# A change to a kernel

A Trainium2 kernel in raw Bass. Each change is traced through the code before it is run; then its result is given, and at the end why.

## The inputs

From the reference program:

~~~python
D_MODEL = 2048
BATCH = 1
SEQ = 256
DEPTH = 2
CHUNK = 64
Q_BLOCK = 128
NORM_EPS = 1e-6
A_HEADS = 8
A_HEAD_DIM = 128
IDX_HEADS = 16
IDX_DIM = 64
TOPK_MAX = 256
POOL_WINDOWS = (2, 4, 8, 16)
POOL_GROUP = 256
POOL_WIDTH = POOL_GROUP * len(POOL_WINDOWS)
C_HEADS = 8
Q_LORA = 512
KV_LORA = 256
QK_NOPE = 128
QK_ROPE = 64
V_HEAD = 128
ROPE_THETA = 10000.0
LRU_WIDTH = 1024
LRU_BLOCKS = 8
LRU_CONV = 4
LRU_C = 8.0
D_FF = 4096
FFN_CONV = 3
A_WIDTH = A_HEADS * A_HEAD_DIM
AB_IN = 3 * A_WIDTH + IDX_HEADS * IDX_DIM + IDX_DIM + IDX_HEADS + POOL_WIDTH
AB_OUT = A_WIDTH + POOL_WIDTH
CD_IN = Q_LORA + KV_LORA + QK_ROPE + 2 * LRU_WIDTH
CD_OUT = C_HEADS * V_HEAD + LRU_WIDTH
N_EVEN = (DEPTH + 1) // 2
N_ODD = DEPTH // 2
D_MIX = D_MODEL
N_GROUPS = 4
GROUP_W = D_MIX // N_GROUPS
HEAD_DIM = 128
N_HEADS = GROUP_W // HEAD_DIM
DIFF_QK_DIM = HEAD_DIM // 2
MOBA_BLOCK = 256
MOBA_TOPK = 3
MOBA_Q_CHUNK = 64
GLA_DK = HEAD_DIM // 2
GLA_DV = HEAD_DIM
GLA_RANK = 16
def setup_inputs(seed=0):
    out = dict(first_inputs(seed))
    for name, value in second_inputs(seed + 1).items():
        if name != "x":
            out[name + "_2"] = value
    return out
def setup_inputs(seed=0):
    import zlib
    import numpy as np
    out = dict(_drawn_inputs(seed))
    spreads = {}
    factors = {'q_norm_g': 4.454,
     'kv_norm_g': 3.309,
     'lru_ba': 5.176,
     'norm_g_2': 4.965,
     'fox_fb_2': 64.0,
     'diff_lam_2': 8.0,
     'diff_norm_g_2': 8.0,
     'gla_ba_2': 7.293,
     'gla_norm_g_2': 8.0,
     'final_norm_g_2': 7.681}
    for name, (base, spread) in spreads.items():
        noise = np.random.default_rng([zlib.crc32(name.encode()), seed]).standard_normal(out[name].shape)
        drawn = base * np.exp(spread * noise) if base else spread * noise
        out[name] = jnp.asarray(drawn.astype(out[name].dtype))
    for name, factor in factors.items():
        out[name] = (out[name] * factor).astype(out[name].dtype)
    return out
~~~

## The kernel

This version passes the check below. Parts that the changes do not touch are left out, as marked.

~~~python
import concourse.bass as bass
from concourse import mybir
from contextlib import ExitStack
import numpy as np
P = 128
T = 256
KT = 16
D_MODEL = KT * P
UB = 8
RAW = 4
SPLIT = 4
BANKS = 4
# ... lines 13 to 21 left out
TAB = [("ident", 128), ("ones", 256), ("chunk", 256), ("causal", 256), ("diff_cos", 256), ("diff_sin", 256),
# ... lines 23 to 33 left out
AB_POOL, AB_SEL, AB_ACC, AB_KI = 42, 58, 60, 62
CD_CQ, CD_CKV, CD_KR, CD_XL, CD_YG = 0, 4, 6, 8, 16
CD_GR, CD_A, CD_SQ = 0, 8, (24, 60)
CD_NHI, CD_NLO, CD_QN, CD_QR, CD_KN, CD_V = 16, 22, 28, 36, 40, 48
CD_KRZ, CD_COS, CD_SIN = 56, 58, 59
Z_MISC, Z_GQ, Z_GK, Z_FQ, Z_FK, Z_DQ, Z_DK, Z_MQ, Z_MK, Z_G, Z_V = 0, 1, 3, 5, 9, 13, 17, 21, 25, 29, 45
# ... lines 40 to 58 left out
def program(nc, xT, pos, w, vec, tab, out, n_units):
# ... lines 60 to 62 left out
    with ctx:
        def sb(name, shape, dt=f32):
            return ctx.enter_context(nc.sbuf_tensor(name, shape, dt))
        with nc.sbuf_tensor("BIGR", [P, 64, T], f32r) as BIGR:
# ... lines 67 to 82 left out
        BANK = [ctx.enter_context(nc.psum_tensor(f"BANK{b}", [P, 512], f32)) for b in range(8)]
        sems = {}
        def sem(name):
            if name not in sems:
                sems[name] = ctx.enter_context(nc.semaphore(name))
            return sems[name]
# ... lines 89 to 92 left out
        ident, ones = tcol("ident", P), tcol("ones", P)
        def step_no(counts, name, n=1):
            counts[name] = counts.get(name, 0) + n
            return counts[name]
        class Run:
            def __init__(self, n, blocks, form, src, kind, dst=0, last=False, wide=False):
                self.n, self.blocks, self.form, self.src, self.wide = n, blocks, form, src, wide
# ... lines 100 to 102 left out
        FFN = {l: [Run(64, KT, "f", "H", "ffn", l, wide=True), Run(16, FF_T, "f", "HID", "m", wide=True)] for l in (0, 1)}
# ... lines 104 to 109 left out
        RUN_PROJ, RUN_VALUES = Run(29, KT, "f", "H", "f", Z_MISC, wide=True), Run(16, KT, "q", "H", "q", Z_V)
        RUN_GATES, RUN_GATES_2 = Run(8, KT, "f", "H", "f", Z_G, wide=True), Run(8, KT, "f", "H", "f", Z_G + 8)
        RUN_ADD = Run(16, KT, "f", "MIXED", "add", wide=True)
        RUN_END = Run(16, KT, "f", "MIXED", "add", last=True, wide=True)
# ... lines 114 to 153 left out
        def big(k, lo=0, hi=T):
            return BIG[:, k, lo:hi]
# ... lines 156 to 194 left out
        def head_small(what, h, at, n=1):
            return small(SM + 12 * (h % 2) + {"negmax": 0, "sums": 4, "recips": 8}[what] + at, n)
# ... lines 197 to 201 left out
        RS_COL, ROOT_1, EPS_COL, NEG_LAM, LAM_E, TOP8, LRU_C, FOX_F, SM = 0, 8, 9, 12, 14, 16, 24, 32, 40
        def small(at, n=1):
            return SMALL[:, at:at + n]
        class Short:
            def __init__(self, n, blocks, form, hi, lo):
                self.n, self.blocks, self.form, self.hi, self.lo = n, blocks, form, hi, lo
# ... lines 208 to 223 left out
        Q_RUN = Short(12, 4, "f", lambda m, k: BIGR[:, CD_NHI + k, :], lambda m, k: BIGR[:, CD_NLO + k, :])
        KN_RUN = Short(8, 2, "f", lambda m, k: BIGR[:, CD_NHI + 4 + k, :], lambda m, k: BIGR[:, CD_NLO + 4 + k, :])
        KV_RUN = Short(8, 2, "v", KN_RUN.hi, KN_RUN.lo)
# ... lines 227 to 232 left out
        GROUPS = ("gla", "fox", "diff", "moba")
        GROUP_OUT = {"gla": Z_GQ, "fox": Z_FQ, "diff": Z_DQ, "moba": Z_MQ}
        GATES = (("gla", 0, 4), ("fox", 0, 4), ("diff", 0, 4), ("moba", 0, 2), ("moba", 2, 4))
# ... lines 236 to 238 left out
        def gate_out(n):
            group, lo, hi = GATES[n]
            return slice(GROUP_OUT[group] + lo, GROUP_OUT[group] + hi)
        def gate_z(n):
            group, lo, hi = GATES[n]
            at = Z_G + 4 * GROUPS.index(group)
            return slice(at + lo, at + hi)
# ... lines 246 to 250 left out
        def mixed_halves(k):
            hi, lo = GROUP_OUT[GROUPS[k // 4]] + k % 4, Z_G + k
            return BIGR[:, hi:lo + 1:lo - hi, :]
# ... lines 254 to 304 left out
        second = sum(r.n for r in (*FFN[0], RUN_C, RUN_X, Q_RUN, KN_RUN, KV_RUN, LRU_RUN, RUN_Y, RUN_LRU, FIRST_HEADS, LAST_HEADS))
# ... lines 306 to 322 left out
        def begin(c, units, outputs):
            at = c.get("unit", 0), c.get("output", 0)
            c["unit"], c["output"] = at[0] + units, at[1] + outputs
            return at
        def least(i):
            return i if isinstance(i, int) else 1
# ... lines 329 to 346 left out
        def _(pe):
            c = {}
            mm = nc.tensor.matmul
            def high_part(bank, s, kk, hi, lo, start):
                mm(bank[:, 0:T], WHI[s][:, kk, :], hi, start=start, stop=False)
# ... lines 352 to 354 left out
            def low_part(bank, s, kk, hi, stop):
                return mm(bank[:, 0:T], WLO[s][:, kk, :], hi, start=False, stop=stop)
            def high_tokens(pair, n, s, kk, hi, lo, start):
                for t in (0, 1):
                    for x in (hi, lo):
                        mm(pair[t][:, 0:n * P], x[:, t * P:(t + 1) * P],
                           WHI[s][:, kk:kk + n, :].rearrange("p a b -> p (a b)"), start=start and x is hi, stop=False)
            def low_tokens(pair, n, s, kk, hi, stop):
                for t in (0, 1):
                    last = mm(pair[t][:, 0:n * P], hi[:, t * P:(t + 1) * P],
                              WLO[s][:, kk:kk + n, :].rearrange("p a b -> p (a b)"), start=False, stop=stop)
                return last
            def occupy(bank, n):
                for _ in range(n):
                    mm(bank[:, 0:T], ident, tcol("ones", T), start=True, stop=True)
# ... lines 370 to 372 left out
                    pe.wait_ge(sem("bank_free"), o0 + 4 * (quad - 1) if quad else o0 - 2)
# ... lines 374 to 385 left out
            def lead(r, u0, o0):
                banks = lead_banks(o0)
                pe.wait_ge(sem("bank_free"), o0)
                if u0:
                    occupy(banks[0], 2)
                    spread(BANK[o0 % BANKS])
                    occupy(banks[0], 5)
                if u0:
                    lead_pair(r, u0 % SPLIT, banks, u0)
                for h in range(1 if u0 else 0, UB):
                    pe.wait_ge(sem("hi_done"), u0 + h + 1)
                    for kk in (0, 1):
                        k = 2 * h + kk
                        pe.wait_ge(sem("normed_lo"), c["normed"] + k + 1)
                        for o in range(BANKS):
                            if r.wide:
# ... lines 402 to 417 left out
                else:
                    pe.wait_ge(sem("ones"), 16)
# ... lines 420 to 422 left out
            def lead_pair(r, s, banks, u0):
                lows = slice(T, 2 * T) if r.wide else slice(0, T)
                pe.wait_ge(sem("hi_done"), u0 + 1)
                pe.wait_ge(sem("lo_done"), u0 + 1)
                for k in (0, 1):
# ... lines 428 to 432 left out
                    pe.wait_ge(sem("normed_lo"), c["normed"] + k + 1)
# ... lines 434 to 439 left out
                pe.wait_ge(sem("bank_free"), o0)
# ... lines 441 to 455 left out
            def pair_sums(p):
# ... lines 457 to 459 left out
                last = mm(BANK[7][:, 0:T], ones, TM[:, 2 * p % 8, :], start=p == 0, stop=p == UB - 1)
                last.then_inc(sem("sq_read" if p < UB - 1 else "summed"), 1)
            def sums():
                pe.wait_ge(sem("sq_added"), added_until(step_no(c, "added")))
                mm(BANK[7][:, 0:T], ones, TM[:, 4, :], start=True, stop=False)
                pe.wait_ge(sem("sq_done"), 16 * step_no(c, "event"))
                mm(BANK[7][:, 0:T], ones, TM[:, 3, :], start=False, stop=True).then_inc(sem("summed"), 1)
            def sums_by_token():
# ... lines 468 to 472 left out
                for t in (0, 1):
                    mm(at(t), tokens_of(4, t), ones[:, 0:1], start=t == 0, stop=False)
                for k in range(ADDED[n - 1], 16):
                    pe.wait_ge(sem("sq_done"), done - 15 + k)
                    for t in (0, 1):
                        last = mm(at(t), tokens_of(k % 4, t), ones[:, 0:1], start=False, stop=k == 15 and t == 1)
                last.then_inc(sem("summed"), 1)
            def spread(bank):
                pe.wait_ge(sem("factors"), step_no(c, "factors"))
                for t in (0, 1):
                    last = mm(bank[:, t * P:(t + 1) * P], small(RECIP_COL + t).broadcast_to([P, P]), ident,
                              start=True, stop=True)
                last.then_inc(sem("spread"), 1)
            def columns():
                c["columns"] = False
                pe.wait_ge(sem("rs_done"), c["rs_done"])
                for t in (0, 1):
                    last = mm(BANK[7][:, T + t:T + t + 1], RS[0:1, t * P:(t + 1) * P], ones[0:1, 0:1], start=True, stop=True)
                last.then_inc(sem("rs_turned"), 1)
            def run(r, beside=None, l=0):
                if r.form == "q":
                    return run_q(r)
                u0, o0 = begin(c, r.units, r.n)
                led = BANKS if c.get("lead") else 0
                upo = r.blocks // UB
                src = {"H": lambda k: (HHI[:, k, :], HLO[:, k, :]), "HEADS": lambda k: (HHI[:, k, :], HLO[:, k, :]),
                       "MIXED": mixed, "POOLED": pooled, "LRU": lru_halves,
                       "HID": lambda k: (BIGR[:, k, :], BIGR[:, FF_T + k, :])}[r.src]
                halves = {"H": lambda k: H[:, :, k, :], "MIXED": lambda k: mixed_halves(k),
                          "HID": lambda k: BIGR[:, :, :].rearrange("p (n k) t -> p n k t", n=2)[:, :, k, :]}
                if r.src == "HID":
                    hid = step_no(c, "hid", FF_T) - FF_T
                if led:
                    c["lead"] = False
                    lead(r, u0, o0)
                if r is RUN_LRU:
                    lead_lru(u0, o0)
                    led = BANKS
                def step(i, j):
                    o = i * BANKS + (o0 + j)
                    if r in (RUN_POOLED, RUN_GATES) and isinstance(i, int) and i == 0:
                        pe.wait_ge(sem("bank_free"), o0 - 4 if j < 2 else o0 + 1)
                    elif not isinstance(i, int) or o >= BANKS and not (led and r is not RUN_LRU and i == 1 and j < BANKS - 1):
# ... lines 516 to 522 stand in the diff
                        for kk in range(UB):
                            k = h * UB + kk
                            if c.get("normed") is not None and isinstance(i, int) and i == 0 and j == 0:
                                pe.wait_ge(sem("normed_lo"), c["normed"] + k + 1)
                            if r.src == "HID" and isinstance(i, int) and i == 0 and j == 0:
                                pe.wait_ge(sem("hid_lo"), hid + k + 1)
                            if r.src == "MIXED" and isinstance(i, int) and i == 0 and j == 0 and k in MIXED_STARTS:
                                pe.wait_ge(sem("mixed_lo"), step_no(c, "mixed"))
                            if r.src == "POOLED" and isinstance(i, int) and i == 0 and j == 0:
                                pe.wait_ge(sem("pool_lo"), k + 1)
                            if r.src == "HEADS" and isinstance(i, int) and i == 0 and j == 0:
                                pe.wait_ge(sem("p_head_lo"), k + 1)
                            if r.wide:
                                last = high_wide(BANK[(o0 + j) % BANKS], at % SPLIT, kk, halves[r.src](k), k == 0,
                                                 low_first and k == r.blocks - 1)
                            else:
                                high_part(BANK[(o0 + j) % BANKS], at % SPLIT, kk, *src(k), k == 0)
                        if not low_first:
                            pe.wait_ge(sem("lo_done"), i * (BANKS * upo) + (at + 1))
                        for kk in () if low_first else range(UB):
                            k = h * UB + kk
                            last = low_part(BANK[(o0 + j) % BANKS], at % SPLIT, kk, src(k)[0], k == r.blocks - 1)
                        last.then_inc(sem("unit_used"), 1)
                        tick(c)
                    if isinstance(i, int) and i == 0 and j == 0:
                        if c.get("scale"):
                            sums()
                            step_no(c, "rs_done")
                            c["scale"] = False
                        c["normed"] = None
                    if c.get("columns") and i * BANKS + j == led + 1:
                        columns()
                groups(pe, c, r, step, beside and beside(l, o0), led)
# ... lines 556 to 562 stand in the diff
                    b0 = (m - 1) * r.blocks if r.form == "v" else m * r.blocks
                    s, at = (u0 + b0 // UB) % SPLIT, b0 % UB
                    pair = [BANK[(o0 + m - 1 + t) % BANKS] for t in (0, 1)]
                    bank = BANK[(o0 + m) % BANKS]
                    if at == 0:
                        pe.wait_ge(sem("hi_done"), u0 + b0 // UB + 1)
                    for k in range(r.blocks):
                        if ready and m == 0:
                            ready(k)
                        if r.form == "v":
                            high_tokens(pair, 2, s, at + 2 * k, r.hi(m, k), r.lo(m, k), k == 0)
                        else:
# ... lines 575 to 580 stand in the diff
                        else:
                            last = low_part(bank, s, at + k, r.hi(m, k), k == r.blocks - 1)
                    if r.ends_unit(m):
                        last.then_inc(sem("unit_used"), 1)
                        tick(c)
                    else:
                        last.then_inc(sem("short_out"), 2 if r.form == "v" else 1)
            def new_tiles():
                c["normed"] = c.get("norm_tiles", 0)
                c["norm_tiles"] = c["normed"] + KT
            def first_norm():
                new_tiles()
                c["lead"], c["columns"] = True, True
            def post_norm(name, l, pre, pl):
                sums_by_token()
                new_tiles()
                c["lead"], c["columns"] = True, pre == "norm2"
            def index():
                c["side"] = later(2, scores(c["output"]))
            def scores(o0):
                pe.wait_ge(sem("bank_free"), o0)
                for t in (0, 1):
                    last = mm(BANK[4][:, 16 * t:16 * t + 16], BIG[64:80, AB_MISC, t * P:(t + 1) * P], ident[64:80, 64:80],
                              start=True, stop=True)
                last.then_inc(sem("index_weights"), 1)
                yield
                yield
                for n in range(32):
                    t, h = divmod(n, 16)
# ... lines 610 to 614 left out
                    mm(BANK[4 + n % 4][:, 0:P * (t + 1)], big(AB_QI + h // 2, t * P, (t + 1) * P),
                       big(AB_KI + h % 2, 0, P * (t + 1)), start=True, stop=True).then_inc(sem("logit"), 1)
                    if n % 4 == 3:
                        yield from rest(2)
            def rope(tiles):
                for n, (k, rot, _, _) in enumerate(tiles):
                    g = step_no(c, "rope") - 1
                    if n:
                        pe.wait_ge(sem("rope_read"), g)
                    mm(BANK[5][:, 0:T], tcol(rot, P), big(k), start=True, stop=True)\
                        .then_inc(sem("rope_done"), 1)
                    yield
                pe.wait_ge(sem("rope_read"), c["rope"])
            def mla_norm():
                for n in (4, 2):
                    for k in range(n):
                        pe.wait_ge(sem("squared"), step_no(c, "squared"))
                        mm(BANK[7][:, 0:T], ones, TM[:, k, :], start=k == 0, stop=k == n - 1).then_inc(sem("summed"), 1)
                        if k % 2:
                            yield
                    yield from rest(9)
            def rope_mla(o0):
                pe.wait_ge(sem("bank_free"), o0 + RUN_C.n)
                yield from rope(MLA_ROPE[:1])
                yield from rest(5)
                pe.wait_ge(sem("bank_free"), o0 + RUN_C.n + RUN_X.n + Q_RUN.n)
                yield from rope(MLA_ROPE[1:])
            def mixer_cd():
                o0 = c["output"]
                k0 = o0 + RUN_C.n + RUN_X.n + Q_RUN.n + KN_RUN.n
# ... lines 645 to 655 stand in the diff
            def log_gates(l):
                pe.wait_ge(sem("forget_sum"), l + 1)
                for t in (0, 1):
                    last = mm(BANK[6][:, 4 * t:4 * t + 4], TM[32:36, 1, t * P:(t + 1) * P], ident[32:36, 32:36],
                              start=True, stop=True)
                last.then_inc(sem("forget_cols"), 1)
                yield
                for h in range(4):
                    if h == 1:
                        pe.wait_ge(sem("forget_taken"), l + 1)
                    if h >= 2:
                        pe.wait_ge(sem("fox_bias"), 4 * l + h - 1)
                    mm(BANK[7 - h % 2][:, 0:T], TB[32:36, TO["head_row"] + h * P:TO["head_row"] + (h + 1) * P],
                       TM[32:36, 1, :], start=True, stop=True).then_inc(sem("forget_rows"), 1)
                    yield
                pe.wait_ge(sem("fox_bias"), 4 * l + 4)
                pe.wait_ge(sem("lam_products"), l + 1)
                mm(BANK[6][:, 0:2], ones[0:64, :], SMALL[0:64, LAM_E:LAM_E + 2], start=True, stop=True)\
                    .then_inc(sem("lam_summed"), 1)
                yield
            def head_norm(squares, banks):
                n = step_no(c, "head_norm")
                pe.wait_ge(sem("head_squared"), n)
                for half, bank in enumerate(banks):
                    if half and banks[0] is bank:
                        yield
                        pe.wait_ge(sem("head_mean"), 2 * n - 1)
                    mm(bank[:, :], ones, squares[:, 2 * half:2 * half + 2, :].rearrange("p a b -> p (a b)"),
                       start=True, stop=True).then_inc(sem("head_summed"), 1)
                    yield
            def gla_levels(l, o0):
                pe.wait_ge(sem("bank_free"), o0 + 5)
# ... lines 688 to 722 left out
                pe.wait_ge(sem("bank_free"), v0 + 8)
# ... lines 724 to 736 left out
                pe.wait_ge(sem("bank_free"), p0)
# ... lines 738 to 751 left out
                            pe.wait_ge(sem("bank_free"), v0 + h)
# ... lines 753 to 784 left out
            def attend():
                o0 = c["output"]
                c["side"] = later(10, heads("dsa", 0, o0, o0 + 4))
            def hybrid(l):
                o0 = c["output"]
# ... lines 790 to 794 left out
            def finish():
                sums_by_token()
                spread(BANK[c["output"] % BANKS])
            nothing = lambda *a, **k: None
            head_ready = lambda at: lambda k: pe.wait_ge(sem("p_head_lo"), HEADS_AB + at + k + 1)
            schedule(Engine(
                first_norm=first_norm, run=run, index=index, windows=nothing,
                pool=lambda: (pe.wait_ge(sem("pooled"), 1), short(POOL_RUN)), attend=attend,
                attended=lambda: drain_side(c), post_norm=post_norm, mixer_cd=mixer_cd, queries=queries, lru=lru,
                first_heads=lambda: short(FIRST_HEADS, head_ready(0)),
                last_heads=lambda: short(LAST_HEADS, head_ready(4)),
                hybrid=hybrid, last_gate=lambda l: drain_side(c), finish=finish))
        @block.scalar
        def _(act):
            c = {}
            A = nc.scalar.activation
            def high(at, i, per):
                if isinstance(i, int) and i * per + at >= n_units:
# ... lines 813 to 826 left out
            def table_of_roots():
                A(small(ROOT_1), ones[:, 0:1], ACT.Sqrt)
            def halve(k, name, l):
                A(HHI[:, k, :], X[:, k, :], ACT.Identity, scale=vcol(name, KT * l + k)).then_inc(sem("normed_hi"), 1)
            def first_norm():
                for quarter in range(4):
# ... lines 833 to 836 left out
                    if quarter == 1:
                        act.dma_start(TB[:, :TO["chunk"]], tab[:, :TO["chunk"]]).then_inc(sem("ones"), 16)
                act.wait_ge(sem("eps_set"), 1)
                c["lead"], c["scale"] = ("mix_pre", 0), True
            def root(width, sums=1):
                act.wait_ge(sem("summed"), step_no(c, "summed", sums))
                A(TM[:, 11, :], BANK[7][:, 0:T], ACT.Sqrt, scale=1.0 / width, bias=small(EPS_COL)).then_inc(sem("root"), 1)
# ... lines 844 to 893 left out
                    A(M[:, o, :], bank[:, 0:T], ACT.Copy).then_inc(sem("bank_free"), 1)
                high(u0 + SPLIT + 3, 0, 0)
                tick(c)
            def run(r, beside=None, l=0):
# ... lines 898 to 916 left out
                def step(i, j):
                    bank = BANK[(o0 + j) % BANKS]
                    taps_led = led and r.kind == "ffn" and isinstance(i, int) and (i, j) == (1, 0)
                    ends = r.tail and isinstance(i, int) and i * BANKS + j == r.n - 1
# ... lines 921 to 924 left out
                    if isinstance(i, int) and i == 0 and j == 0:
# ... lines 926 to 934 left out
                        A(M[:, i * BANKS + j, :], bank[:, 0:T], ACT.Copy).then_inc(sem("bank_free"), 1)
                    elif r.kind == "v" and j % 2:
                        for t in (0, 1):
                            A(tokens(r.dst, r.n)[:, t, bass.ds(i * (BANKS * P) + (j - 1) * P, 2 * P)],
                              BANK[(o0 + j - 1 + t) % BANKS][:, 0:T], ACT.Identity, scale=small(RS_COL + t))\
                                .then_inc(sem("bank_free"), 1)
                    elif r.kind == "q" and j == 3:
                        for t, b in enumerate(quad_banks(o0, i)):
                            A(tokens(r.dst, r.n)[:, t, i * 4 * P:(i + 1) * 4 * P], b[:, :], ACT.Identity,
                              scale=small(RS_COL + t))\
                                .then_inc(sem("bank_free"), 2)
                    elif r.kind in ("m", "add"):
                        if not isinstance(i, int) or i:
                            act.wait_ge(sem("sq_added"), i * BANKS + (e + j - 3))
                        act.wait_ge(sem("bank_free"), i * BANKS + (o0 + j + 1))
# ... lines 950 to 962 left out
                def tap(i, j):
                    act.wait_ge(sem("y_scaled"), i * BANKS + (2 * p0 + j + 1))
                    if j % 2 == 0 and least(i) * 2 + p0 + j // 2 >= 2:
                        act.wait_ge(sem("gated"), i * 2 + (p0 + j // 2 - 1))
                    A(TM[:, j % BANKS, :], TM[:, 8 + j % BANKS, :], ACT.Identity, scale=vcol("ffn_w", i * BANKS + (192 * r.dst + 128 + j)),
                      bias=vcol("ffn_b", i * BANKS + (64 * r.dst + j))).then_inc(sem("tap"), 1)
                def gelu(i, j):
                    pair = i * 2 + (p0 + j // 2)
                    act.wait_ge(sem("conv"), i * (2 * BANKS) + 2 * (2 * p0 + j + 1))
                    if least(i) * 2 + p0 + j // 2 >= 2:
                        act.wait_ge(sem("gated"), pair - 1)
# ... lines 974 to 983 left out
            def short(r, leave=None, early=False):
                u0, o0 = begin(c, r.n * r.blocks // UB, r.n)
                for m in range(r.n):
                    if leave and not early:
                        short_wait(act, c, r, u0, m)
                        leave(m, BANK[(o0 + m) % BANKS])
                    elif not early:
                        short_wait(act, c, r, u0, m)
                    elif not r.ends_unit(m):
                        step_no(c, "short_out")
                    if early and m == r.n - 1:
                        leave(m, BANK[(o0 + m) % BANKS])
                    if m == r.last(m) and r.ends_unit(m):
                        high(u0 + SPLIT + ((m + 1) * r.blocks // UB - 1), 0, 0)
                        tick(c)
                    if early and m < r.n - 1:
                        leave(m, BANK[(o0 + m) % BANKS])
            def root_by_token():
                act.wait_ge(sem("summed"), step_no(c, "summed"))
                A(small(ROOT_COL, 2), BANK[7][:, T:T + 2], ACT.Sqrt, scale=1.0 / D_MODEL, bias=small(EPS_COL))\
# ... lines 1004 to 1007 left out
            def index():
                c["side"] = later(1, scores(c["output"]))
            def scores(o0):
                act.wait_ge(sem("bank_free"), o0)
# ... lines 1012 to 1022 left out
            def pool():
                o0 = c["output"]
                def leave(m, bank):
                    act.wait_ge(sem("bank_free"), o0 + m + 1)
                    A(BIGR[:, AB_U + m, :], M[:, 8 + m, :], ACT.Copy).then_inc(sem("pool_hi"), 1)
                short(POOL_RUN, leave)
            def constants():
                act.dma_start(big(60).bitcast(i32), pos).then_inc(sem("positions"), 16)
                yield
                act.wait_ge(sem("lru_abs"), 1)
                A(small(SM + 8, 8), small(SM, 8), ACT.Exp, scale=-1.0).then_inc(sem("lru_exp"), 1)
                yield from rest(12)
                act.wait_ge(sem("angles"), 1)
                A(big(CD_SIN), big(CD_SIN), ACT.Sin).then_inc(sem("sines"), 1)
                A(big(CD_COS), big(CD_COS), ACT.Sin).then_inc(sem("sines"), 1)
            def mla_norm(o0):
                n0 = 0
                for n, width in ((4, 512), (2, 256)):
                    act.wait_ge(sem("bank_free"), o0 + n0 + n)
                    for k in range(n):
                        A(TM[:, k, :], big(CD_CQ + n0 + k), ACT.Square).then_inc(sem("squared"), 1)
                        if k % 2:
                            yield
                    yield from rest(2)
                    root(width, n)
                    yield from rest(3)
                    for k in range(n):
                        act.wait_ge(sem("normed"), step_no(c, "normed"))
                        A(BIGR[:, CD_NHI + n0 + k, :], TM[:, 4 + k, :], ACT.Copy).then_inc(sem("normed_hi"), 1)
                        yield
                    n0 += n
            def conv():
                for n in range(8):
                    act.wait_ge(sem("conv_done"), n + 1)
                    A(BIGR[:, CD_XL + n, :], M[:, n, :], ACT.Copy).then_inc(sem("conv_hi"), 1)
                    if n % 2:
                        yield from rest(4)
            def queries():
# ... lines 1061 to 1066 stand in the diff
            def lru():
                def leave(m, bank):
                    if m < 8:
                        A(big(CD_GR + m), bank[:, 0:T], ACT.Sigmoid, bias=vcol("lru_ba", m)).then_inc(sem("bank_free"), 1)
                        return
                    if m >= 12:
                        act.wait_ge(sem("lru_in"), m - 11)
                    A(TM[:, m % 4, :], bank[:, 0:T], ACT.Sigmoid, bias=vcol("lru_bx", m - 8)).then_inc(sem("bank_free"), 1)
                short(LRU_RUN, leave)
            def states():
                act.wait_ge(sem("lru_scale"), 1)
                for f, to in ((ACT.Exp, lambda n: big(CD_A + n)), (ACT.Tanh, lambda n: M[:, 8 + n, :])):
                    for n in range(8):
                        A(to(n), big(CD_GR + n), f, scale=small(LRU_C + n)).then_inc(sem("lru_a"), 1)
                        if n % 4 == 3:
                            yield
                yield
                for half in (0, 4):
                    act.wait_ge(sem("lru_m2"), half // 4 + 1)
                    m2 = BIG[:, CD_GR + half:CD_GR + half + 4, :]
                    A(m2, m2, ACT.Sqrt, scale=-1.0).then_inc(sem("lru_mult"), 1)
                    yield
            def lru_out(o0):
                for n, N, gap in ((0, 4, 4), (4, 7, 2), (7, 8, 0)):
                    act.wait_ge(sem("bank_free"), o0 + N)
# ... lines 1092 to 1102 stand in the diff
            def mixer_cd():
                o0 = c["output"]
                y0 = o0 + RUN_C.n + RUN_X.n + Q_RUN.n + KN_RUN.n + KV_RUN.n + LRU_RUN.n
                free = c["unit"] + sum(r.units for r in (RUN_C, RUN_X, RUN_Y)) + 12
                c["side"] = together(later(7, constants()), later(10, mla_norm(o0)), later(23, conv()), later(42, states()),
                                     later(51, lru_out(y0)), later(58, heads("mla", 0, free)))
            def last_heads():
                e, o0 = added_until(step_no(c, "added") - 1), c["output"]
                table_of_roots()
                def leave(m, bank):
                    act.wait_ge(sem("bank_free"), o0 + m + 1)
                    square(m, M[:, m, :], "sq_added", e)
                short(LAST_HEADS, leave, early=True)
            def log_gates(l):
                act.wait_ge(sem("forget_abs"), l + 1)
                A(TM[32:36, 1, :], TM[32:36, 1, :], ACT.Exp, scale=-1.0).then_inc(sem("forget_exp"), 1)
                act.wait_ge(sem("forget_exp"), 2 * l + 1)
                A(TM[32:36, 1, :], TM[32:36, 1, :], ACT.Ln, bias=1.0).then_inc(sem("forget_exp"), 1)
                for _ in range(9):
                    yield
                act.wait_ge(sem("lam_summed"), l + 1)
                A(small(LAM_E, 2), BANK[6][:, 0:2], ACT.Exp).then_inc(sem("lam_exp"), 1)
            def head_norm(values, squares, means):
                n = step_no(c, "head_norm")
                A(squares, values, ACT.Square).then_inc(sem("head_squared"), 1)
                for _ in range(means):
                    yield
                act.wait_ge(sem("head_mean"), 2 * n)
                A(squares, squares, ACT.Sqrt).then_inc(sem("head_root"), 1)
# ... lines 1132 to 1134 left out
                act.wait_ge(sem("bank_free"), o0 + 5)
# ... lines 1136 to 1186 left out
                act.wait_ge(sem("bank_free"), o0 + at + 4)
# ... lines 1188 to 1193 left out
                act.wait_ge(sem("bank_free"), g0 + 4 * GROUPS.index(GATES[n][0]) + GATES[n][2])
# ... lines 1195 to 1201 left out
            def hybrid(l):
                o0 = c["output"]
# ... lines 1204 to 1213 left out
            schedule(Engine(
                first_norm=first_norm, run=run, index=index,
                windows=lambda: None, pool=pool, attend=attend, attended=lambda: drain_side(c), post_norm=post_norm,
                mixer_cd=mixer_cd, queries=queries, lru=lru, first_heads=lambda: short(FIRST_HEADS),
                last_heads=last_heads, hybrid=hybrid, last_gate=last_gate, finish=root_by_token))
        @block.vector
        def _(dve):
# ... lines 1221 to 1226 left out
            def low(at, i, per):
                if isinstance(i, int) and i * per + at >= n_units:
# ... lines 1229 to 1234 left out
            def halve(k, name, l):
                dve.wait_ge(sem("normed_hi"), c.get("hi", 0) + k + 1)
                STT(HLO[:, k, :], X[:, k, :], vcol(name, KT * l + k), HHI[:, k, :].bitcast(f32), ALU.mult, ALU.subtract)\
                    .then_inc(sem("normed_lo"), 1)
# ... lines 1239 to 1249 left out
            def columns():
                c["columns"] = False
                dve.wait_ge(sem("rs_turned"), step_no(c, "rs_turned"))
                v.tensor_copy(small(RS_COL, 2), BANK[7][:, T:T + 2]).then_inc(sem("rs_columns"), 1)
            def lead(r, u0, o0, leave):
# ... lines 1255 to 1284 left out
                c["hi"] = c.get("hi", 0) + KT
# ... lines 1286 to 1297 left out
            def run(r, beside=None, l=0):
# ... lines 1299 to 1308 left out
                def scaled(i, j, bank):
                    if r.kind == "f":
                        at = BIG[:, i * BANKS + (r.dst + j), :]
                        if r.wide:
                            then(both(at, bank))
                        TT(at, at if r.wide else bank[:, 0:T], RS[:, :], ALU.mult).then_inc(sem("bank_free"), 1)
# ... lines 1315 to 1318 left out
                    both(y, bank).then_inc(sem("bank_free"), 1)
# ... lines 1320 to 1325 left out
                def step(i, j):
                    bank = BANK[(o0 + j) % BANKS]
                    taps_led = led and r.kind == "ffn" and isinstance(i, int) and (i, j) == (1, 0)
# ... lines 1329 to 1332 left out
                    if isinstance(i, int) and i == 0 and j == 0:
# ... lines 1334 to 1339 left out
                    if r.kind == "add" and not r.last and not (isinstance(i, int) and i == 0 and j == 0):
# ... lines 1341 to 1345 left out
                        TT(m, m, bank[:, 0:T], ALU.add).then_inc(sem("bank_free"), 1)
                    if r.src == "HID":
                        both(M[:, i * BANKS + j, :], bank).then_inc(sem("bank_free"), 1)
                    if r.kind == "add":
                        x = X[:, i * BANKS + j, :]
                        if r.wide:
                            TT(x, x, bank[:, 0:T], ALU.add).then_inc(sem("half_added"), 1)
                            dve.wait_ge(sem("half_added"), i * BANKS + (a0 + j + 1))
                            TT(x, x, bank[:, T:2 * T], ALU.add).then_inc(sem("bank_free"), 1)
                        else:
                            TT(x, x, bank[:, 0:T], ALU.add).then_inc(sem("bank_free"), 1)
# ... lines 1357 to 1360 left out
                    if r.kind == "m" and isinstance(i, int) and i * BANKS + j == r.n - 1:
# ... lines 1362 to 1366 left out
                def low_of(k, n):
                    dve.wait_ge(sem("normed_hi"), n + c["hi"])
                    STT(HLO[:, k, :], X[:, k, :], vcol("norm2", k + KT), HHI[:, k, :].bitcast(f32),
                        ALU.mult, ALU.subtract).then_inc(sem("normed_lo"), 1)
# ... lines 1371 to 1380 left out
                if r.kind == "add":
                    c["scale"], c["columns"] = True, not r.last
                    if not r.last:
                        low_of(KT - 1, KT)
                        c["hi"] += KT
            def short(r, leave=None):
                u0, o0 = begin(c, r.n * r.blocks // UB, r.n)
                for m in range(r.n):
                    if leave:
                        short_wait(dve, c, r, u0, m)
                        leave(m, BANK[(o0 + m) % BANKS])
                    elif not r.ends_unit(m):
                        step_no(c, "short_out")
                    if r is LAST_HEADS and m in (r.n - 3, r.n - 1):
                        c.setdefault("owed", {})[1 if m < r.n - 1 else 2] = u0 + SPLIT + ((m + 1) * r.blocks // UB - 1)
                    elif m == r.last(m) and r.ends_unit(m):
                        low(u0 + SPLIT + ((m + 1) * r.blocks // UB - 1), 0, 0)
                        tick(c)
            def factors_by_token():
                dve.wait_ge(sem("root"), step_no(c, "rstd"))
                v.reciprocal(small(RECIP_COL, 2), small(ROOT_COL, 2)).then_inc(sem("factors"), 1)
# ... lines 1402 to 1404 left out
            def index():
                c["side"] = scores(c["output"])
            def scores(o0):
                dve.wait_ge(sem("bank_free"), o0)
# ... lines 1409 to 1437 left out
                for _ in range(K_TOP // 8):
                    v.max(small(TOP8, 8), work[0])
                    then(v.max(small(SM, 8), work[1]))
                    v.match_replace(work[0], small(TOP8, 8), work[0], TAKEN)
                    then(v.match_replace(work[1], small(SM, 8), work[1], TAKEN))
# ... lines 1443 to 1447 left out
            def pool():
                o0 = c["output"]
                def leave(m, bank):
                    TS(M[:, 8 + m, :], bank[:, 0:T], vcol("pool_b", m), vcol("pool_scale", m), ALU.add, ALU.mult)\
                        .then_inc(sem("bank_free"), 1)
                    dve.wait_ge(sem("bank_free"), o0 + m + 1)
# ... lines 1454 to 1459 left out
                short(POOL_RUN, leave)
                half(7)
            def constants():
                lam = V[:, VO["lru_lam"]:VO["lru_lam"] + 8]
                STT(small(SM, 8), lam, -1.0, lam, ALU.mult, ALU.max).then_inc(sem("lru_abs"), 1)
# ... lines 1465 to 1485 left out
                e, z, z2, p = small(SM + 8, 8), small(SM, 8), small(SM + 16, 8), small(LRU_C, 8)
# ... lines 1487 to 1499 left out
            def mla_norm():
                n0 = 0
                for n, width, gain in ((4, 512, "q_norm"), (2, 256, "kv_norm")):
                    g0 = c["hi"]
                    c["hi"] = g0 + n
# ... lines 1505 to 1507 left out
                    for k in range(n + 2):
# ... lines 1509 to 1511 left out
                        if k >= 2:
                            dve.wait_ge(sem("normed_hi"), g0 + k - 1)
                            TT(BIGR[:, CD_NLO + n0 + k - 2, :], TM[:, 2 + k, :],
                               BIGR[:, CD_NHI + n0 + k - 2, :].bitcast(f32), ALU.subtract).then_inc(sem("normed_lo"), 1)
# ... lines 1516 to 1521 left out
                    dve.wait_ge(sem("bank_free"), o0 + n + 2)
# ... lines 1523 to 1535 left out
            def queries():
                for r in (Q_RUN, KN_RUN, KV_RUN):
                    short(r)
            def lru():
                o0 = c["output"]
                def leave(m, bank):
                    if m >= 8:
                        dve.wait_ge(sem("bank_free"), o0 + m + 1)
                        TT(M[:, m - 8, :], M[:, m - 8, :], TM[:, m % 4, :], ALU.mult).then_inc(sem("lru_in"), 1)
                short(LRU_RUN, leave)
            def states():
                part = lambda at, half: BIG[:, at + half:at + half + 4, :]
                for half, to in zip((0, 4), CD_SQ):
                    dve.wait_ge(sem("lru_a"), half + 4)
                    then(TT(BIG[:, to:to + 4, :], part(CD_A, half), part(CD_A, half), ALU.mult))
                    yield
                for half, sq in zip((0, 4), CD_SQ):
                    dve.wait_ge(sem("lru_a"), 8 + half + 4)
                    STT(part(CD_GR, half), BIG[:, sq:sq + 4, :], 1.0, M[:, 8 + half:12 + half, :], ALU.add, ALU.mult)\
                        .then_inc(sem("lru_m2"), 1)
                    yield
                yield
                for half in (0, 4):
                    dve.wait_ge(sem("lru_mult"), half // 4 + 1)
                    b = M[:, half:half + 4, :]
                    then(TT(b, b, part(CD_GR, half), ALU.mult))
                    yield
                for n in range(8):
                    last = v.tensor_tensor_scan(big(CD_GR + n), big(CD_A + n), M[:, n, :], 0.0, ALU.mult, ALU.add)
                    if n % 2:
# ... lines 1566 to 1579 stand in the diff
                TT(h, h, BIG[:, CD_YG + n:CD_YG + N, :], ALU.mult).then_inc(sem("lru_out"), 1)
            def low_half(n, N, done):
                dve.wait_ge(sem("lru_hi"), done)
                TT(BIGR[:, CD_YG + n:CD_YG + N, :], BIG[:, CD_GR + n:CD_GR + N, :],
                   BIGR[:, CD_A + n:CD_A + N, :].bitcast(f32), ALU.subtract).then_inc(sem("lru_lo"), N - n)
            def rope(tiles):
                for n, (k, rot, cos, sin) in enumerate(tiles):
                    g = step_no(c, "rope")
                    dve.wait_ge(sem("rope_done"), g)
                    TT(TM[:, 10 + n % 2, :], BANK[5][:, 0:T], sin, ALU.mult).then_inc(sem("rope_read"), 1)
                    then(TT(big(k), big(k), cos, ALU.mult))
                    TT(big(k), big(k), TM[:, 10 + n % 2, :], ALU.add).then_inc(sem("roped"), 1)
                    yield
                dve.wait_ge(sem("roped"), c["rope"])
            def turn(l, n):
                kind, at = TURNS[n]
                x = BIG[:, at:at + 4, :]
                dve.wait_ge(sem("swapped"), 16 * step_no(c, "swapped", len(TURN_ROWS[kind])))
                TT(SWAPPED, SWAPPED, across(f"{kind}_sin"), ALU.mult).then_inc(sem("turn"), 1)
                yield
                TT(x, x, across(f"{kind}_cos"), ALU.mult).then_inc(sem("turn"), 1)
                yield
                dve.wait_ge(sem("turn"), step_no(c, "turn", 2))
                TT(x, x, SWAPPED, ALU.add).then_inc(sem("roped"), 4)
                yield
            def rope_mla():
                v.memset(BIG[64:128, CD_KRZ, :], 0.0)
                v.memset(BIG[0:64, CD_KRZ + 1, :], 0.0)
                dve.wait_ge(sem("sines"), 2)
# ... lines 1609 to 1613 left out
            def mixer_cd():
                o0 = c["output"]
# ... lines 1616 to 1619 left out
                TT(M[:, m, :], M[:, m, :], bank[:, 0:T], ALU.add).then_inc(sem("bank_free"), 1)
            def log_gates(l):
# ... lines 1622 to 1629 left out
                v.tensor_tensor_scan(e, TB[rows, TO["ones"]:TO["ones"] + T], x, 0.0, ALU.mult, ALU.add)\
# ... lines 1631 to 1634 left out
                v.tensor_copy(small(FOX_F, 8), BANK[6][:, 0:8]).then_inc(sem("forget_taken"), 1)
# ... lines 1636 to 1639 left out
                for h in range(4):
                    dve.wait_ge(sem("forget_rows"), 4 * l + h + 1)
                    for t in (0, 1):
                        W = P * (t + 1)
                        last = STT(M[:, 2 * h + t, 0:W], BANK[7 - h % 2][:, 0:W], small(FOX_F + 4 * t + h),
# ... lines 1645 to 1651 left out
                then(TT(small(NEG_LAM), small(LAM_E + 1), small(LAM_E), ALU.subtract))
                then(TS(small(NEG_LAM), small(NEG_LAM), -LAM0[l], None, ALU.add))
# ... lines 1654 to 1671 left out
            def gla_levels(l):
# ... lines 1673 to 1682 left out
                for i in (0, 1):
                    last = v.tensor_tensor_scan(CUM[:, i, :], tcol("ones", T), TM[:, 4 + i, :], 0.0, ALU.mult, ALU.add)
# ... lines 1685 to 1757 left out
            def heads(kind, l):
# ... lines 1759 to 1761 left out
                for k in range(a.n + (3 if a.split else 2)):
# ... lines 1763 to 1778 left out
                    if k < a.n:
                        dve.wait_ge(sem("p_powered"), h0 + k + 1)
                        then(v.reciprocal(head_small("recips", k, 0, 2 * a.sets), head_small("sums", k, 0, 2 * a.sets)))
                        if a.sets == 2:
                            then(TS(head_small("recips", k, 2, 2), head_small("recips", k, 2, 2), small(NEG_LAM), None, ALU.mult))
# ... lines 1784 to 1825 left out
            def finish():
# ... lines 1827 to 1829 left out
                rs = BANK[c["output"] % BANKS][:, 0:T].rearrange("p (a t) -> p a t", a=1)
# ... lines 1831 to 1833 left out
            schedule(Engine(
# ... lines 1835 to 1837 left out
                first_heads=lambda: short(FIRST_HEADS, add_partial), last_heads=lambda: short(LAST_HEADS, add_partial),
                hybrid=hybrid, last_gate=last_gate, finish=finish))
        @block.gpsimd
        def _(pool):
# ... lines 1842 to 1846 left out
            def run(r, beside=None, l=0):
# ... lines 1848 to 1851 left out
                if r.kind == "ffn":
# ... lines 1853 to 1857 left out
                        pool.wait_ge(sem("bank_free"), i * BANKS + (o0 + j + 1))
                        g.tensor_tensor(y, y, RS[:, :], ALU.mult).then_inc(sem("y_scaled"), 1)
                    def gate(i, k):
# ... lines 1861 to 1863 left out
                        g.tensor_tensor(a, TM[:, 4 + k % 2, :], TM[:, 2 * (k % 2) + 1, :], ALU.mult).then_inc(sem("gated"), 1)
                        pool.wait_ge(sem("gated"), done)
# ... lines 1866 to 1901 left out
            def windows():
                pool.wait_ge(sem("tables"), 16)
                pool.wait_ge(sem("bank_free"), RUN_INDEX.n + RUN_U.n)
                for gr in range(4):
# ... lines 1906 to 1919 left out
                    hi = BIGR[:, AB_POOL + 2 * gr:AB_POOL + 2 * gr + 2, :]
                    lo = BIGR[:, AB_POOL + 8 + 2 * gr:AB_POOL + 10 + 2 * gr, :]
                    then(g.tensor_copy(hi, mean))
                    last = g.tensor_tensor(lo, mean, hi.bitcast(f32), ALU.subtract)
# ... lines 1924 to 1935 left out
            def first_norm():
                g.memset(small(EPS_COL), EPS).then_inc(sem("eps_set"), 1)
# ... lines 1938 to 1945 left out
def stream(a):
    K, N = a.shape
    b = a.reshape(K // P, P, N // P, P).transpose(2, 0, 1, 3).reshape(-1, UB, P, P)
    return b.transpose(0, 2, 1, 3).reshape(-1, P, UB * P)
def stream_pairs(a):
    K, N = a.shape
    return a.reshape(K // P, P, N // (2 * P), 2, P).transpose(2, 0, 3, 1, 4).reshape(-1, UB, P, P)\
        .transpose(0, 2, 1, 3).reshape(-1, P, UB * P)
def stream_quads(a):
    K, N = a.shape
# ... lines 1956 to 1966 left out
def rope_tables(dim, rot, theta):
    freq = (theta ** (-np.arange(0, rot, 2) / rot)).astype(np.float32)
    ang = (np.arange(T, dtype=np.float32)[:, None] * freq[None, :]).astype(np.float32)
    cos, sin = np.ones((P, T), np.float32), np.zeros((P, T), np.float32)
# ... lines 1971 to 1975 left out
def tables():
    t = {}
    t["ident"] = np.eye(P, dtype=np.float32)
    t["ones"] = np.ones((P, T), np.float32)
# ... lines 1980 to 2061 left out
~~~

## The check

Each version is built for the chip and then run in the instruction-level simulator with its race detector on. The run must end, and the outputs must be finite and agree with the reference within bounds. A version can fail by a data race, a semaphore race, a deadlock, NaN or inf, wrong values, a read of memory that it has not written, or a refusal by the build. The simulator fills memory that was never written with NaN and refuses most reads of bytes that still belong to an earlier tile. The race detector takes semaphore waits and drains, with what follows from them, as order. Queue order serves between TensorE's matmuls and transposes, except in the row-tile case below; on another engine it does not order a compute instruction's write after an earlier compute instruction's read, whatever the distance. It also counts as data races, when nothing orders them, two engines on one PSUM bank and 32-partition quadrant, reads included; two matmuls from different row tiles of one tiling mode into one bank and quadrant; and two Pool instructions in which different Q7 cores both read or both write the same 16 partitions, the cores being counted from each operand's start partition. A wait on an engine's compute instruction covers its earlier compute instructions. Most reads of SBUF or PSUM bytes last written under another tensor's name are refused, padding included.

## Change 1, to the kernel above

~~~diff
--- before.py
+++ after.py
@@ -516,7 +516,7 @@
                         pe.wait_ge(sem("bank_free"), o - (BANKS - 1))
                     for h in range(upo):
                         at = u0 + j * upo + h
-                        low_first = r.wide and h % 2 == 1 and not (isinstance(i, int) and i == 0 and j == 0)
+                        low_first = r.wide and h % 2 == 1 and not (isinstance(i, int) and i < 2)
                         pe.wait_ge(sem("lo_done" if low_first else "hi_done"), i * (BANKS * upo) + (at + 1))
                         for kk in range(UB) if low_first else ():
                             low_part(BANK[(o0 + j) % BANKS], at % SPLIT, kk, src(h * UB + kk)[0], False)
@@ -556,7 +556,7 @@
                 if r.src == "MIXED":
                     new_tiles()
                     c["scale"], c["columns"] = not r.last, not r.last
-            def short(r, ready=None):
+            def short(r, ready=None, earlier_free=False):
                 u0, o0 = begin(c, r.n * r.blocks // UB, r.n)
                 for m in range(1, r.n, 2) if r.form == "v" else range(r.n):
                     pe.wait_ge(sem("bank_free"), o0 + m - (BANKS - 1))
@@ -575,6 +575,8 @@
                             high_part(bank, s, at + k, r.hi(m, k), r.lo(m, k), k == 0)
                     if at == 0:
                         pe.wait_ge(sem("lo_done"), u0 + b0 // UB + 1)
+                    if earlier_free and m == 0:
+                        pe.wait_ge(sem("bank_free"), o0)
                     for k in range(r.blocks):
                         if r.form == "v":
                             last = low_tokens(pair, 2, s, at + 2 * k, r.hi(m, k), k == r.blocks - 1)
@@ -645,11 +647,11 @@
                 c["side"] = together(later(11, mla_norm()), later(31, rope_mla(o0)),
                                      later(58, heads("mla", 0, k0, k0 + KV_RUN.n)))
             def queries():
-                pe.wait_ge(sem("bank_free"), c["output"] - (BANKS - 1))
-                occupy(BANK[c["output"] % BANKS], 6)
-                pe.wait_ge(sem("normed_lo"), step_no(c, "norm_tiles", 6))
-                for r in (Q_RUN, KN_RUN, KV_RUN):
-                    short(r)
+                pe.wait_ge(sem("normed_lo"), step_no(c, "norm_tiles", 4))
+                short(Q_RUN, earlier_free=True)
+                pe.wait_ge(sem("normed_lo"), step_no(c, "norm_tiles", 2))
+                short(KN_RUN)
+                short(KV_RUN)
             def lru():
                 pe.wait_ge(sem("conv_split"), 8)
                 short(LRU_RUN)
@@ -1061,6 +1063,7 @@
                 copy_to = lambda at: lambda m, bank: A(big(at + m), bank[:, 0:T], ACT.Copy).then_inc(sem("bank_free"), 1)
                 short(Q_RUN, copy_to(CD_QN))
                 short(KN_RUN, copy_to(CD_KN))
+                A(small(ROOT_1), ones[:, 0:1], ACT.Sigmoid)
                 short(KV_RUN, lambda m, bank: A(tokens(CD_V, 8)[:, m % 2, m // 2 * 2 * P:(m // 2 + 1) * 2 * P],
                                                 bank[:, 0:T], ACT.Copy)
                       .then_inc(sem("bank_free"), 1))
@@ -1092,11 +1095,12 @@
                     y = BIG[:, CD_YG + n:CD_YG + N, :]
                     A(y, y, ACT.Gelu_apprx_tanh).then_inc(sem("lru_gelu"), 1)
                     if n == 7:
-                        hi(4, 7, 2)
-                        hi(7, 8, 3)
+                        hi(4, 7, 3)
+                        hi(7, 8, 4)
                     yield from rest(gap)
                     if n == 0:
-                        hi(0, 4, 1)
+                        hi(0, 2, 1)
+                        hi(2, 4, 2)
             def hi(n, N, done):
                 act.wait_ge(sem("lru_out"), done)
                 A(BIGR[:, CD_A + n:CD_A + N, :], BIG[:, CD_GR + n:CD_GR + N, :], ACT.Copy).then_inc(sem("lru_hi"), 1)
@@ -1566,14 +1570,16 @@
                         then(last)
                         yield
             def lru_out():
-                gated(0, 4, 1)
-                low_half(0, 4, 1)
+                gated(0, 2, 1)
+                gated(2, 4, 1)
+                low_half(0, 2, 1)
+                low_half(2, 4, 2)
                 yield
                 gated(4, 7, 2)
                 yield
                 gated(7, 8, 3)
-                low_half(4, 7, 2)
-                low_half(7, 8, 3)
+                low_half(4, 7, 3)
+                low_half(7, 8, 4)
             def gated(n, N, done):
                 dve.wait_ge(sem("lru_gelu"), done)
                 h = BIG[:, CD_GR + n:CD_GR + N, :]
~~~

### Trace

1. The hunks, in order.
- PE `run.step`: `low_first` is now false for every static group `i < 2`, not only (0,0). Touches `lo_done`, `hi_done`, `unit_used`, banks 0 to 3.
- PE `short`: new flag `earlier_free`, adding `pe.wait_ge(sem("bank_free"), o0)` at m == 0 before the low parts.
- PE `queries`: drops one `bank_free` wait and `occupy`; splits the `normed_lo` wait of 6 into 4 and 2. Tiles CD_NHI 16..21, CD_NLO 22..27, CD_QN 28..35, CD_QR 36..39, CD_KN 40..47.
- ACT `queries`: a new Sigmoid into `small(ROOT_1)`, SMALL column 8.
- ACT `lru_out`: `hi` calls go from 3 to 4; `lru_out`, `lru_hi`.
- DVE `lru_out`: `gated` and `low_half` go from 3 to 4 calls; `lru_gelu`, `lru_out`, `lru_hi`, `lru_lo`.

2. `low_first`. With upo = 16/8 = 2 and i = 1, j = 0, h = 1, the unit now waits `hi_done` at 8 + at + 1, runs `high_wide` with stop False for k = 8..15, waits `lo_done` at the same value, and runs `low_part` with stop at k == 15. `last` is the final `low_part`, carrying `unit_used`. Both halves of the weight are waited for, and `start` still falls only on k == 0. The Trainium skill, "TensorE: Matmul & The Clock Gate", states that matmuls start and end in program order, so the one increment covers the unit. Sums into columns 0:T only change their order of addition. Closed by `pe.wait_ge(sem("lo_done"), i * (BANKS * upo) + (at + 1))`.

3. Removed block in `queries`. The wait `bank_free >= output - 3` goes, but `short` at m = 0 waits `o0 + 0 - (BANKS - 1)`, the same value, before the first write of BANK[o0 % 4]. `occupy` wrote only data that `start=True` at k == 0 overwrote. Nothing read it.

4. Split `normed_lo` wait. Let N be the count before `mla_norm`. DVE increments four times for n0 = 0 (CD_NLO 22..25), then twice for n0 = 4 (26, 27). Q_RUN reads k = 0..3: hi 16..19, lo 22..25, so N + 4 suffices; each lo write waits `normed_hi` at `g0 + k - 1`, which covers the hi tile. KN_RUN reads 20, 21, 26, 27 after N + 6. The counter total stays 6. The operand reads are ordered.

5. What else did N + 6 order? Q_RUN's outputs are written by ACT: `copy_to(CD_QN)` writes `big(28 + m)`, m = 0..11, tiles 28..39. ACT's `queries` code itself is at the same place in ACT's stream, so ACT-side order is unchanged; only the PE-carried order from DVE shrinks, from DVE's sixth `normed_lo` instruction to its fourth. Question: does DVE touch tiles 28..39 between those two instructions? Between them `mla_norm` reads BANK[7], TM 11, CD_CKV tiles 4, 5 and writes TM 4, 5, 10 and tiles 26, 27; `constants` and `conv`, whose bodies are partly left out, run in the same side code. The printed parts of `constants` use SMALL, tiles 58, 59 and 60. None is 28..39 in the printed lines.

6. The outer run. RUN_X outputs (o0 - 8 .. o0 - 1) are drained by DVE `scaled` with `bank_free`, and Q_RUN's by ACT with the same semaphore. Question: can ACT's first increment arrive while DVE's are outstanding, so a `bank_free` wait is met by mixed increments? ACT's m = 0 copy waits `short_wait` on `short_out`, incremented by m = 0's last low part. That part now follows `pe.wait_ge(sem("bank_free"), o0)`, so all o0 earlier increments precede ACT's o0 + 1. Earlier the N + 6 wait could carry this order; the new line carries it directly. PE m = 1 waits o0 - 2, m = 3 waits o0, m = 4 waits o0 + 1, met only by ACT's m = 0 copy. m = 11 waits o0 + 8. No ambiguity. This also orders tiles 28..39 after DVE's last RUN_X drain.

7. Deadlock from starting Q_RUN earlier? PE's side generator `mla_norm` issues the kv sums (`squared`, `summed`) at ticks. Before the change PE blocked on N + 6 at the entry of `queries`, which required those sums to be issued before it; their ticks are counted in RUN_C and RUN_X and do not move. Ticks: `later(11, mla_norm())` takes 2 + 9 + 1 yields, ending the kv sums near tick 23; RUN_C and RUN_X hold about 8 + 8 outputs × 2 units = 32 ticks. ACT's and DVE's kv parts precede their `queries` likewise, since ACT's Q copies could not otherwise have followed N + 6. The wait at o0 depends on DVE drains that depend only on earlier work. No cycle forms.

8. The new Sigmoid: operands `small(8)` fp32 SBUF and `ones[:, 0:1]`, the same form as `table_of_roots`. `ones` was loaded by ACT's DMA on `sem("ones")`; the earlier root and PE waits on it lie far before. Column 8 is ROOT_1; RS_COL is 0..1, EPS_COL 9, so no overlap. No printed line reads column 8. Question: write-after-write against `table_of_roots` in `last_heads` and earlier calls on ACT? After the Sigmoid, the KV_RUN copies increment `bank_free`, PE waits on them, and ACT later waits on `short_out`, `lru_out` and others that follow; a wait on an engine's compute instruction covers its earlier compute instructions, so the Sigmoid is complete before the later Sqrt. Backwards, ACT's Q_RUN waits follow PE waits on `normed_lo`, which follow ACT's `normed_hi`. Both sides are ordered.

9. LRU counts. ACT's three Gelus give `lru_gelu` 1, 2, 3 for tiles 0..3, 4..6, 7. DVE: `gated(0,2,1)` gives `lru_out` 1, `gated(2,4,1)` 2, `gated(4,7,2)` 3, `gated(7,8,3)` 4. ACT: `hi(0,2,1)`, `hi(2,4,2)`, `hi(4,7,3)`, `hi(7,8,4)` match, giving `lru_hi` 1..4. DVE `low_half` waits 1, 2, 3, 4 for the same ranges. `lru_lo` increments by N - n: 2, 4, 7, 8 cumulative against 4, 7, 8 before. The PE's `lru_lo` wait is left out; a per-tile wait k + 1 is met at 2 for tiles 0, 1 and at 4 for tiles 2, 3, each after its write, and every earlier reached value is still reached.

10. LRU order. ACT: Gelu 1, hi 1, hi 2, Gelu 2, Gelu 3, hi 3, hi 4. DVE: gated 1, 2, low 1, 2, gated 3, 4, low 3, 4. Each wait's producer has no dependence on it. `low_half(0,2)` writes tiles 16, 17, which `gated(0,2)` read; the chain `lru_out` 1, `lru_hi` 1 orders it. `hi(2,4)` writes CD_A tiles 10, 11 after `lru_out` 2, covering DVE's earlier scans. The two `gated` calls touch disjoint tiles.

11. No fault follows from the printed lines. The riskiest new access is ACT's early Q_RUN copy and its `bank_free` increment beside DVE's RUN_X drains, closed by `pe.wait_ge(sem("bank_free"), o0)`. Residual risk lies in the left-out DVE side code of step 5. The version should pass.

Verdict before the run: it passes the check (chance of passing: 80 in 100).

### Result

The version passed the check. It also gave the right result on a Trainium2 chip.

## Why change 1 passed

A near version failed with a semaphore race:

~~~text
SemaphoreRace: PE (I-5497) waits for semaphore $107 bank_free >= 176, which can be met by DVE (I-20467) (incremented it to 176) and also by Activation (I-16383) (incremented it to 177): on hardware the wait may pass after either.
~~~

From that version to this one:

~~~diff
--- before.py
+++ after.py
@@ -557,5 +557,5 @@
                     new_tiles()
                     c["scale"], c["columns"] = not r.last, not r.last
-            def short(r, ready=None):
+            def short(r, ready=None, earlier_free=False):
                 u0, o0 = begin(c, r.n * r.blocks // UB, r.n)
                 for m in range(1, r.n, 2) if r.form == "v" else range(r.n):
@@ -576,4 +576,6 @@
                     if at == 0:
                         pe.wait_ge(sem("lo_done"), u0 + b0 // UB + 1)
+                    if earlier_free and m == 0:
+                        pe.wait_ge(sem("bank_free"), o0)
                     for k in range(r.blocks):
                         if r.form == "v":
@@ -647,5 +649,5 @@
             def queries():
                 pe.wait_ge(sem("normed_lo"), step_no(c, "norm_tiles", 4))
-                short(Q_RUN)
+                short(Q_RUN, earlier_free=True)
                 pe.wait_ge(sem("normed_lo"), step_no(c, "norm_tiles", 2))
                 short(KN_RUN)
~~~

The weak place is `bank_free`, a semaphore that both DVE and ACT increment. DVE's `scaled` raises it for the "f" runs ahead of `queries`. ACT's `copy_to(CD_QN)` raises it for Q_RUN. The change lets Q_RUN start after 4 `normed_lo` counts instead of 6 and drops `occupy`. The wait at m = 0, `o0 + m - (BANKS - 1)`, asks only for o0 - 3, so three earlier drains may still be open.

The near version stops there. ACT's first copy can then increment beside DVE's last drain. Its message shows a PE wait for `bank_free >= 176` that DVE's increment to 176 or Activation's to 177 can meet. These are likely o0, the wait at m = 3, and the m = 0 copy. That wait guards BANK[(o0 + 3) % 4], the bank of output o0 - 1. On a chip PE could overwrite it before DVE had read it (not run).

The deciding rule fits the message: an increment that a wait did not count, but that could meet it in place of one that it counted, must be ordered after the wait or after the increments that the wait counted. `pe.wait_ge(sem("bank_free"), o0)` stands before the low parts of m = 0, whose last matmul raises `short_out`. ACT's copy waits on that through `short_wait` (body left out), so all o0 earlier increments land before o0 + 1. In the kernel before the change the wait for 6 likely gave this order.

The trace in hindsight. Step 6 decided it: it named the mixed DVE and ACT increments of `bank_free` and closed them with `pe.wait_ge(sem("bank_free"), o0)`, the line the near version lacks. Several rested on unprinted lines. Step 5 relied on the left-out lines of DVE's `constants`, `conv` and `mla_norm`; in the printed `mla_norm` code BANK[7] is read by ACT's `root`, and no printed DVE line of `mla_norm` reads it. Step 6 assumed the body of `short_wait` and RUN_X as 8 outputs drained by DVE. Step 7 guessed "about 8 + 8 outputs" for its 32 ticks. Step 9 assumed a per-tile `lru_lo` wait. The pass settles, for the simulator, that no race on tiles 28..39, no deadlock and no `lru_lo` mismatch arose.

To carry over. When a change lets a run start earlier and its banks are freed on a counting semaphore that the previous run's drain engine also increments, check that the new engine's first increment is ordered, for each wait that does not count it, after that wait or after the increments that the wait counted; a producer wait for the previous run's full count before releasing that increment is one way.
